# A change to a kernel

A Trainium2 kernel in raw Bass. Each change is traced through the code before it is run; then its result is given, and at the end why.

## The inputs

From the reference program:

~~~python
D_MODEL = 1024
BATCH = 1
SEQ = 256
DEPTH = 1
SB_HEADS = 8
SB_HEAD_DIM = 64
SB_WIDTH = SB_HEADS * SB_HEAD_DIM
SB_BLOCK = 128
POOL_WINDOWS = (2, 4, 8, 16)
POOL_GROUPS = 4
POOL_GROUP_DIM = 64
POOL_WIDTH = POOL_GROUPS * POOL_GROUP_DIM
GM_GROUPS = 4
GM_GROUP_DIM = 64
GM_WIDTH = GM_GROUPS * GM_GROUP_DIM
GM_CHUNK = 128
N_BRANCH = 3
D_FF = 4 * D_MODEL
RMS_EPS = 1e-6
IN_SIZES = (SB_WIDTH, SB_WIDTH, SB_WIDTH, POOL_WIDTH, GM_WIDTH, GM_WIDTH, N_BRANCH * D_MODEL)
D_IN = sum(IN_SIZES)
IN_SPLITS = tuple(int(s) for s in np.cumsum(IN_SIZES)[:-1])
DEPTH_2 = 2
N_MIXERS = 2
N_CONV_LAYERS = (DEPTH_2 + 1) // 2
N_ATTN_LAYERS = DEPTH_2 // 2
N_HEADS = 16
HEAD_DIM = D_MODEL // N_HEADS
MOBA_BLOCK = 256
MOBA_TOP_K = 3
Q_CHUNK = 64
CONV_WIDTH = 31
D_FF_2 = 4 * D_MODEL
N_MOD = 6
EPS = 1e-6
_drawn_inputs = setup_inputs
def setup_inputs(seed=0):
    out = dict(first_inputs(seed))
    for name, value in second_inputs(seed + 1).items():
        if name != "x":
            out[name + "_2"] = value
    return out
def setup_inputs(seed=0):
    import zlib
    import numpy as np
    out = dict(_drawn_inputs(seed))
    spreads = {}
    factors = {'gm_gain': 4.664,
     'b_spatial': 3.01,
     'mix_norm_g_2': 3.805,
     'conv_b_in_2': 8.0,
     'conv_dw_b_2': 8.0,
     'conv_ln_g_2': 4.692,
     'conv_ln_b_2': 8.0,
     'conv_b_out_2': 8.0,
     'attn_q_norm_g_2': 8.0,
     'attn_k_norm_g_2': 8.0}
    for name, (base, spread) in spreads.items():
        noise = np.random.default_rng([zlib.crc32(name.encode()), seed]).standard_normal(out[name].shape)
        drawn = base * np.exp(spread * noise) if base else spread * noise
        out[name] = __import__('jax').numpy.asarray(drawn.astype(out[name].dtype))
    for name, factor in factors.items():
        out[name] = (out[name] * factor).astype(out[name].dtype)
    return out
~~~

## The kernel

This version passes the check below. Parts that the changes do not touch are left out, as marked.

~~~python
from contextlib import ExitStack
import numpy as np
import concourse.bass as bass
from concourse import mybir
ALU = mybir.AluOpType
ACT = mybir.ActivationFunctionType
AX = mybir.AxisListType
F32 = mybir.dt.float32
F32R = mybir.dt.float32r
I32 = mybir.dt.int32
P = 128
SEQ = 256
TT = SEQ // P
D = 1024
KT = D // P
# ... lines 16 to 20 left out
SB_HEADS = 8
AT_HEADS = 16
TAPS = 31
PAD = TAPS - 1
SCALE = HD ** -0.5
NEG = -1e30
FAR = -3e37
WINDOWS = (2, 4, 8, 16)
U_Q, U_K, U_V, U_PU, U_GV, U_GATE = 0, 2, 4, 6, 8, 9
U_BR = 21
U_OUT = 25
U_MLP = (29, 73, 121)
U_CIN, U_COUT = 61, 69
U_QKV, U_WO = 105, 117
N_UNITS = 153
C_ID, C_ONE, C_TRI, C_M01, C_KEEP, C_NEG, C_DIST, C_SEL, C_END = 0, 128, 256, 384, 512, 640, 768, 1152, 1184
PARAMS = {}
_at = 0
for _name, _n in (("g_mix_pre", 8), ("g_ff_pre", 8), ("mix_g", 16), ("mlp_g", 16), ("conv_b_in", 16),
                  ("conv_dw_b", 8), ("conv_ln_g", 8), ("conv_ln_b", 8), ("pool_scale", 2), ("c", 8)):
    PARAMS[_name] = (_at, _n)
    _at += _n
N_MISC = _at
PARAMS["ada_b"] = (128, 96)
TAP_GROUPS = 8
CH = 32
STRIPS = P // CH
# ... lines 48 to 53 stand in the diff
    c = np.zeros((P, C_END), np.float32)
    i = np.arange(P)
    c[:, C_ID:C_ID + P] = np.eye(P)
    c[:, C_ONE:C_ONE + P] = 1.0
    c[:, C_TRI:C_TRI + P] = i[:, None] > i[None, :]
    c[:, C_M01:C_M01 + P] = i[:, None] < i[None, :]
    c[:, C_KEEP:C_KEEP + P] = i[:, None] <= i[None, :]
    c[:, C_NEG:C_NEG + P] = np.where(i[:, None] < i[None, :], 0.0, NEG)
    near = np.where(i[None, :] <= i[:, None], i[None, :] - i[:, None], FAR)
    c[:, C_DIST:C_DIST + P] = near
    c[:, C_DIST + P:C_DIST + 2 * P] = i[None, :] - i[:, None] - P
    c[:, C_DIST + 2 * P:C_SEL] = near
    c[:, C_SEL:] = i[:, None] % CH == np.arange(CH)[None, :]
    inv = np.zeros((P, 2, SEQ), np.float32)
    t = np.arange(SEQ) + 1.0
    for g, w in enumerate(WINDOWS):
        inv[HD * (g % 2):HD * (g % 2) + HD, g // 2] = 1.0 / np.minimum(t, float(w))
    return c, inv.reshape(P, 2 * SEQ)
def build_kernel(nc, x, w_in, w_pool, pool_scale, gm_gain, w_spatial, b_spatial, w_br_sb, w_br_pool,
                 w_br_gm, w_out, g_mix_pre, g_mix_post, g_ff_pre, g_ff_post, w_ff_in, w_ff_out,
                 c_2, ada_w_2, ada_b_2, mix_norm_g_2, mlp_norm_g_2, conv_w_in_2, conv_b_in_2,
                 conv_dw_2, conv_dw_b_2, conv_ln_g_2, conv_ln_b_2, conv_w_out_2, conv_b_out_2,
                 attn_w_qkv_2, attn_q_norm_g_2, attn_k_norm_g_2, attn_w_o_2, mlp_w1_2, mlp_w2_2,
                 consts, inv_count, out):
    ctx = ExitStack()
    with ctx:
        size = [(nc.sbuf_base + 63) // 64 * 64]
# ... lines 81 to 97 left out
        hTh = place("hTh", [P, KT, SEQ], F32R)
        hTl = place("hTl", [P, KT, SEQ], F32R)
        hid_area = area("hid", 16384)
        cst = place("cst", [P, C_END])
        pcol = place("pcol", [P, N_PCOL])
        modT = place("modT", [P, 96])
        cond = place("cond", [P, 16])
        stat = place("stat", [P, 352])
        zero_r = place("zero_r", [P, P], F32R)
        qk_gain = place("qk_gain", [P, 2])
        ada_area = area("ada", 16384)
        row_area = area("rows", 12288)
        acc_area = area("acc", 2048)
        big = area("big", 33600)
        assert size[0] <= nc.sbuf_usable_end
        hidh = hid_area("hidh", 0, [P, 8, SEQ], F32R)
        hidl = hid_area("hidl", 8192, [P, 8, SEQ], F32R)
        ada_raw = ada_area("ada_raw", 0, [P, 2, 4, 512])
        ada_acc = acc_area("ada_acc", 0, [P, 512])
        pool_mean = acc_area("pool_mean", 0, [P, 2, SEQ])
        row_a = row_area("row_a", 0, [P, D])
        row_b = row_area("row_b", 4096, [P, D])
        row_c = row_area("row_c", 8192, [P, D])
        junk_act = big("junk_act", 1024, [P, TT, 2, 512])
        junk_dve = big("junk_dve", 9216, [P, 512])
        row_s = big("row_s", 11264, [P, SEQ])
        y_tmp = big("y_tmp", 12288, [P, D])
        relu = big("relu", 16384, [P, 4 * SEQ])
        sqr = big("sqr", 20480, [P, 4 * SEQ])
# ... lines 127 to 133 stand in the diff
        kT = big("kT", 28672, [P, 4, SEQ])
        gv_sq = big("gv_sq", 16384, [P, SEQ])
        gm_row = big("gm_row", 20480, [P, SEQ])
        vS = ada_area("vS", 0, [P, TT, 512])
        sbt = ada_area("sbt", 4096, [P, 2, 3, 384])
        gt = ada_area("gt", 4096, [P, 3, 512])
        gv = ada_area("gv", 13312, [P, TT, SEQ])
        wpd = big("wpd", 21504, [P, 2, P])
        wsT = row_area("wsT", 0, [P, 4, P])
        pp = row_area("pp", 2048, [P, 2, 16 + SEQ])
        pa = row_area("pa", 4224, [P, 2, 16 + SEQ])
        pb = row_area("pb", 6400, [P, 2, 16 + SEQ])
        gu = row_area("gu", 8576, [P, 2, SEQ])
        bsp = row_area("bsp", 10624, [P, 2, P])
        inv = big("inv", 22528, [P, 2, SEQ])
        u_pad = big("u_pad", 0, [P, 2, 2, U_COLS])
        taps4 = big("taps4", 4608, [P, 3, 2, STRIPS, REP_COLS])
        cmean = big("cmean", 32064, [P, SEQ])
        cacc = hid_area("cacc", 0, [P, KT, SEQ])
        cxc = hid_area("cxc", 8192, [P, KT, SEQ])
        cvar = hid_area("cvar", 14336, [P, SEQ])
        ctmp = hid_area("ctmp", 15360, [P, SEQ])
        csg = row_area("csg", 4096, [P, 2, 2, SEQ])
        cshift = row_area("cshift", 4096, [P, SEQ])
        crstd = row_area("crstd", 5120, [P, SEQ])
        dw_sel = ada_area("dw_sel", 8192, [P, 2, TAP_GROUPS, STRIPS, CH])
        mid_acc = [hid_area("mid_acc0", 8192, [P, 512]), ada_acc]
        Qs = big("Qs", 0, [P, TT, D])
        Ks = big("Ks", 8192, [P, TT, D])
        Vs = big("Vs", 16384, [P, TT, D])
        aS = hid_area("aS", 0, [P, 4, 2, 384])
        aT = big("aT", 24576, [P, 2, 2, 384])
        qT2 = ada_area("qT2", 0, [P, KT, SEQ])
        kT2 = ada_area("kT2", 8192, [P, KT, SEQ])
        ps = ctx.enter_context(nc.psum_tensor("ps", [P, 8, 512], F32))
        ident = cst[:, C_ID:C_ID + P]
# ... lines 170 to 176 left out
        def par(name, j=0, n=1):
            at = PARAMS[name][0] + j
            return pcol[:, at:at + n]
# ... lines 180 to 205 left out
        dve_chain = sem("dve_chain")
# ... lines 207 to 259 left out
        glu_sig = sem("glu_sig")
        u_ok = sem("u_ok")
        dw_in = sem("dw_in")
# ... lines 263 to 265 left out
        sel_made = sem("sel_made")
        conv_pe = sem("conv_pe")
# ... lines 268 to 315 left out
        def load(sp, n, src, j=None):
# ... lines 317 to 323 left out
        def unit_w(pe, u, j, act_h, act_l, k0, bank, first, nk=4):
# ... lines 325 to 328 left out
            for k4 in range(0, nk, 4):
                for ct in range(UNIT // nk // P):
                    o = ps[:, bank + ct // 2, (ct % 2) * SEQ:(ct % 2 + 1) * SEQ]
                    c = slice(ct * P, (ct + 1) * P)
                    for k in range(k4, k4 + 4):
                        mm(pe, o, wh[:, k, c], act_h[:, k0 + k], first and k == 0 and ct % 2 == 0)
# ... lines 335 to 378 left out
        def unit_x(pe, u, j, act_h, act_l, k0, outs, first, nk=4, cols=512, final=False, need=None, tail=None):
# ... lines 380 to 392 left out
            if tail is not None:
                products(outs(0, 0), 0, slice(0, cols), first).then_inc(tile0_done, 1)
                products(outs(1, 0)[:, 0:SEQ], 1, slice(0, SEQ), first).then_inc(tile1_half, 1)
# ... lines 396 to 398 left out
            for tt in range(TT):
                for c in range(parts):
                    last = products(outs(tt, c), tt, slice(c * cols, (c + 1) * cols), first,
# ... lines 402 to 436 left out
        def x_transposes(pe, norm, ks, tt):
            for k in ks:
                o = tr_bank(k, NORM_BANKS[norm])[:, tt * P:(tt + 1) * P]
                last = nc.tensor.transpose(o, X[:, tt, k * P:(k + 1) * P], ident)
                if k % 2 and tt == TT - 1:
                    last.then_inc(tr_done, 1)
        def row_of_rstd(pe, norm):
            pe.wait_ge(rstd_ok, norm + 1)
            for tt in range(TT):
                last = nc.tensor.matmul(ps[:, ROW_BANK[norm], tt * P:(tt + 1) * P],
                                        rstd_col(0, tt).broadcast_to([P, P]), ident, start=True, stop=True)
# ... lines 448 to 476 left out
        def hT_act(act, norm, bias=None):
# ... lines 478 to 480 left out
            for k in range(KT):
                if norm == 0 and 1 <= k < KT - 1:
# ... lines 483 to 493 left out
        def hT_dve(dve, norm, b, scale, bias=None):
# ... lines 495 to 500 left out
            for kk in range(KT):
                k = kk + 1
                if k < KT:
# ... lines 504 to 506 left out
                dve.wait_ge(whole_made, 8 * norm + kk + 1)
                dve.wait_ge(hT_hi, 8 * b + kk + 1)
                if bias is None:
                    ins = nc.vector.tensor_tensor(hTl[:, kk], whole[:, kk], hTh[:, kk].bitcast(F32),
                                                  ALU.subtract)
                else:
                    ins = nc.vector.scalar_tensor_tensor(out=hTl[:, kk], in0=whole[:, kk], scalar=bias(kk),
                                                         in1=hTh[:, kk].bitcast(F32), op0=ALU.add,
                                                         op1=ALU.subtract)
                ins.then_inc(hT_lo, 1)
                if norm == 0 and k < KT:
                    first_lo_dve(dve, k)
        links = {"dve": 0, "act": 0, "pool": 0}
        def link(dve, ins):
            links["dve"] += 1
            ins.then_inc(dve_chain, 1)
            dve.wait_ge(dve_chain, links["dve"])
# ... lines 524 to 531 left out
        def rsqrt(dve, y, ss, v, a, n, ss2=None):
            if ss2 is None:
                link(dve, nc.vector.tensor_scalar(a, ss, 1.0 / n, EPS, ALU.mult, ALU.add))
            else:
                link(dve, nc.vector.scalar_tensor_tensor(out=a, in0=ss, scalar=EPS, in1=ss2, op0=ALU.add,
                                                         op1=ALU.add))
# ... lines 538 to 541 left out
            link(dve, nc.vector.tensor_scalar(y.bitcast(I32), y.bitcast(I32), -1.0, RSQRT_MAGIC,
                                              ALU.mult, ALU.add))
            for _ in range(3):
                link(dve, nc.vector.tensor_tensor(a, y, y, ALU.mult))
                link(dve, nc.vector.tensor_tensor(a, a, v, ALU.mult))
                link(dve, nc.vector.scalar_tensor_tensor(out=y, in0=a, scalar=1.5, in1=y, op0=ALU.add,
# ... lines 548 to 570 left out
        def first_sum_dve(dve, post, tt):
            nc.vector.tensor_scalar(first_col(post, tt), ss_col(post, 0, tt), EPS, None,
                                    ALU.add).then_inc(first_sums, 1)
# ... lines 574 to 576 left out
        def half_mean_dve(dve, root, post, tt):
            dve.wait_ge(first_sums, root + tt + 1)
            link(dve, nc.vector.tensor_scalar(half_col(post, tt), ss_col(post, 1, tt), first_col(post, tt), -0.5,
                                              ALU.add, ALU.mult))
        def newton_dve(dve, root, post, tt):
# ... lines 582 to 586 left out
            link(dve, nc.vector.scalar_tensor_tensor(out=y, in0=a, scalar=1.5, in1=y, op0=ALU.add, op1=ALU.mult))
# ... lines 588 to 629 left out
        def norm_dve(dve, norm, scale=None, between=lambda: None, scales=lambda: None):
# ... lines 631 to 641 left out
            else:
                dve.wait_ge(ss_act, SS_BEFORE[norm] + 4)
                dve.wait_ge(first_sums, root + 1)
                nc.vector.scalar_tensor_tensor(out=first_col(0, 1), in0=ss_col(0, 0, 1), scalar=EPS,
                                               in1=PART_SS, op0=ALU.add, op1=ALU.add).then_inc(first_sums, 1)
# ... lines 647 to 651 left out
            link(dve, nc.vector.tensor_tensor(v, ss_col(0, 1, 0, TT), first_col(0, 0, TT), ALU.add))
# ... lines 653 to 660 left out
            nc.vector.scalar_tensor_tensor(out=y, in0=a, scalar=1.5, in1=y, op0=ALU.add,
# ... lines 662 to 664 left out
        def stay_warm(n, bank=7, by=None):
            for _ in range(n):
                nc.tensor.matmul(ps[:, bank, 0:P], ident if by is None else by, ident if by is None else by,
                                 start=True, stop=True)
        def norm_pe(pe, norm, between=None):
            early, late = range(KT // 2), range(KT // 2, KT)
            if norm == 0:
                for tt in range(TT):
                    pe.wait_ge(x_in[tt], 16)
                    x_transposes(pe, norm, range(KT), tt)
# ... lines 675 to 724 left out
        def post_dve(dve, which, last, row):
# ... lines 726 to 729 left out
            def update(tt, c, done):
                x = halves(X, tt)[c]
                nc.vector.scalar_tensor_tensor(out=x, in0=y_half(tt, c), scalar=rstd_col(1, tt), in1=x,
                                               op0=ALU.mult, op1=ALU.add).then_inc(done, 1)
# ... lines 734 to 749 left out
        def gated_dve(dve, which, last, row, scale=None, base=0, between=lambda: None):
            for tt, c in QUARTERS[:3]:
# ... lines 752 to 754 left out
                nc.vector.tensor_tensor(x, x, y, ALU.add).then_inc((x_half, x_ver)[c], 1)
# ... lines 756 to 761 left out
            nc.vector.tensor_tensor(x, x, y, ALU.add).then_inc(x_part, 1)
# ... lines 763 to 766 left out
            nc.vector.tensor_tensor(x, x, y, ALU.add).then_inc(x_ver, 1)
# ... lines 768 to 778 left out
        def keep_row(dve, number, biases, row, half):
# ... lines 780 to 782 left out
            nc.vector.tensor_tensor(r, ps[:, 7], r, ALU.add).then_inc(ada_kept, 1)
# ... lines 784 to 789 left out
        def keep_four(dve):
            dve.wait_ge(ada_cols, FOUR + 1)
            nc.vector.tensor_tensor(modT[:, 0:16], ps[:, 7, 0:16], ada_bT[:, 0:16], ALU.add).then_inc(ada_kept, 1)
# ... lines 793 to 795 left out
        def mlp_pe(pe, m):
# ... lines 797 to 804 left out
            def first(u, j, kept):
# ... lines 806 to 816 left out
            def two_chunks(i, sums):
                n, s = 8 * i + (u0 + 2), u0 + 2
                first(n, s, 2 * i + (7 * m + 1))
# ... lines 820 to 822 left out
                first(n + 4, s + 4, 2 * i + (7 * m + 2))
# ... lines 824 to 834 left out
            first(n, n, 7 * m + 7)
# ... lines 836 to 909 left out
        def ada_half(dve, number, h, rows, acc):
            for k in range(4):
# ... lines 912 to 915 left out
                else:
                    dve.wait_ge(ada_step, step)
                    ins = nc.vector.scalar_tensor_tensor(out=acc, in0=w, scalar=s, in1=acc,
                                                         op0=ALU.mult, op1=ALU.add)
# ... lines 920 to 923 left out
        def ada_keep(dve, chunk, bank=6):
# ... lines 925 to 927 left out
            nc.vector.tensor_tensor(modT[:, at], ps[:, bank, 0:4], ada_bT[:, at], ALU.add).then_inc(ada_kept, 1)
# ... lines 929 to 976 left out
        def mlp_sp(sp, m, w1, w2, ada_free):
            u0 = U_MLP[m]
            v1, v2 = rows3(w1), rows3(w2)
            def first(n, j, c, h):
                load(sp, n, v1[:, 4 * h:4 * h + 4, bass.ds(c * 512, 512)], j)
            def second(n, j, c, h):
                load(sp, n, v2[:, bass.ds(c * 4, 4), h * 512:h * 512 + 512], j)
            for h in range(2):
                first(u0 + h, u0 + h, 0, h)
            sp.wait_ge(*ada_free)
            if m == 1:
                sp.wait_ge(ada_step, 8 + 8 * MID_PAST)
            for h in range(2):
                ada_load(sp, ADA_HEAD[m], h)
            for h in range(2):
                first(u0 + 2 + h, u0 + 2 + h, 1, h)
            for h in range(2):
                second(u0 + 4 + h, u0 + 4 + h, 0, h)
            def two_chunks(i):
                n, s = 8 * i + (u0 + 6), u0 + 6
                for j in range(8):
                    c = 2 * i + (2, 1, 3, 2)[j // 2]
                    (first, second)[j // 2 % 2](n + j, s + j, c, j % 2)
                    if m < 2 and j % 2 == 0:
                        ada_load(sp, ada_loop(m, i)[j // 4], j // 2 % 2)
            with nc.sync.Fori(0, 2, 1) as i:
                two_chunks(i)
            two_chunks(2)
            for h in range(2):
                second(u0 + 30 + h, u0 + 30 + h, 7, h)
                ada_load(sp, ADA_TAIL[m], h)
        ada_bT = par("ada_b", 0, 96)
        qsq = big("qsq", 24576, [P, TT, 512])
# ... lines 1010 to 1019 left out
        PAR_SRC = (("g_mix_pre", g_mix_pre), ("g_ff_pre", g_ff_pre), ("mix_g", mix_norm_g_2),
                   ("mlp_g", mlp_norm_g_2), ("conv_b_in", conv_b_in_2), ("conv_dw_b", conv_dw_b_2),
# ... lines 1022 to 1046 left out
        def parameters_in(eng, which, landed):
            for name, src in which:
                at, n = PARAMS[name]
# ... lines 1050 to 1057 left out
        def _(sp):
# ... lines 1059 to 1077 left out
            for c in range(4):
                for h in range(2):
                    if c == 0 and h == 0:
# ... lines 1081 to 1084 left out
                        continue
                    load(sp, 2 * c + h, win[:, 4 * h:4 * h + 4, 512 * c:512 * c + 512])
                    if 2 * c + h == 1:
                        sp.dma_start(cst[:, P:C_END], consts[:, P:C_END]).then_inc(cst_in, 16)
                    if 2 * c + h == 3:
                        parameter_loads()
                    elif 2 * c + h >= 5:
                        half = 2 * c + h - 5
                        ada_load(sp, ADA_IN[half // 2], half % 2)
            load(sp, U_GV, win[:, :, 2048:2304])
            for c in range(6):
                for h in range(2):
                    n = 2304 + 512 * c
                    load(sp, U_GATE + 2 * c + h, win[:, 4 * h:4 * h + 4, n:n + 512])
                    if c == 0 and h == 0:
                        ada_load(sp, ADA_IN[1], 1)
                    if c == 0 and h == 1:
                        misc_loads()
            load(sp, U_BR, rows3(w_br_pool[0]))
            load(sp, U_BR + 1, rows3(w_br_gm[0]))
            for c in range(2):
                load(sp, U_BR + 2 + c, rows3(w_br_sb[0])[:, :, 512 * c:512 * c + 512])
            def square(first, w):
                for c in range(2):
                    for h in range(2):
                        load(sp, first + 2 * c + h, rows3(w)[:, 4 * h:4 * h + 4, 512 * c:512 * c + 512])
            square(U_OUT, w_out[0])
            sp.wait_ge(z_done, SB_HEADS)
            for q in range(TAP_GROUPS):
                n = min(4, TAPS - 4 * q)
# ... lines 1115 to 1120 stand in the diff
                     rows3(conv_w_in_2[0])[:, :, D * h + SEQ * c:D * h + SEQ * c + SEQ])
            def cout(c, h):
                load(sp, U_COUT + 2 * h + c, rows3(conv_w_out_2[0])[:, 4 * h:4 * h + 4, 512 * c:512 * c + 512])
            def spread(c):
                sp.wait_ge(u_ok, 2 * c + 2)
                if c == 3:
                    sp.wait_ge(conv_pe, 2)
                for j in range(STRIPS):
                    for t in range(4):
                        sp.dma_start(taps4[CH * t:CH * t + CH, c % 3, :, j, :],
                                     u_pad[CH * j:CH * j + CH, c % 2, :, t:t + REP_COLS]).then_inc(
                                         taps_landed[c % 3], 16)
            for c in range(4):
                for h in range(2):
                    cin(c, h)
                    if c == 1:
                        ada_load(sp, ADA_LAST[0], h)
            spread(0)
            for c in range(2):
                cout(c, 0)
            spread(1)
            for c in range(2):
# ... lines 1143 to 1149 stand in the diff
                         rows3(attn_w_qkv_2[0])[:, 4 * h:4 * h + 4, 512 * c:512 * c + 512])
                    if c == 1:
                        ada_load(sp, ADA_LAST[1], h)
            for h in range(2):
                for c in range(2):
                    load(sp, U_WO + 2 * h + c, rows3(attn_w_o_2[0])[:, 4 * h:4 * h + 4, 512 * c:512 * c + 512])
            mlp_sp(sp, 2, mlp_w1_2[1], mlp_w2_2[1], (s_z, AT_HEADS))
            for tt in range(TT):
                sp.wait_ge(x_ver, 2 * 5 + tt + 1)
                sp.dma_start(out[0, tt * P:(tt + 1) * P, :], X[:, tt]).then_inc(out_sem, 16)
            sp.wait_ge(out_sem, 32)
        @block.tensor
        def _(pe):
            pe.wait_ge(zero_ok, 1)
            stay_warm(8, 2, zero_r[:].bitcast(F32))
            pe.wait_ge(ident_in, 16)
            def first_parameters():
                parameters_landed(pe)
                nc.tensor.transpose(ps[:, 0, 0:N_MISC], prow[0:N_MISC, 0],
                                    ident[0:N_MISC, 0:N_MISC]).then_inc(par_tr, 1)
            norm_pe(pe, 0, first_parameters)
            def other_parameters():
                pe.wait_ge(par_in[1], 16 * N_PAR_DMAS[1])
                nc.tensor.transpose(ps[:, 7, 0:96], prow[0:96, 1], ident[0:96, 0:96])
                for g in range(4):
                    last = nc.tensor.transpose(ps[:, 6, g * P:(g + 1) * P], wsrow[:, g], ident)
                last.then_inc(par_tr, 1)
            for c, bank in ((0, 0), (1, 2)):
                if c == 0:
# ... lines 1179 to 1182 left out
                    continue
# ... lines 1184 to 1262 left out
            def merged_transposes(c):
                pe.wait_ge(merged, 2 * c + 2)
                for tt in range(TT):
                    for k in range(4 * c, 4 * c + 4):
                        last = nc.tensor.transpose(tr_bank(k)[:, tt * P:(tt + 1) * P],
                                                   gate[:, c, tt, (k % 4) * P:(k % 4 + 1) * P], ident)
                        if tt and k % 2:
                            last.then_inc(tr_done, 1)
            pe.wait_ge(pool_gated, 1)
            branch_tile(pe, 0, 0)
            branch_tile(pe, 0, 1)
            pe.wait_ge(pool_gated, 2)
            branch_tile(pe, 1, 0)
            merged_transposes(0)
            branch_tile(pe, 1, 1)
            def square(first, b, between):
                for c in range(2):
                    if c:
                        between()
                    for h in range(2):
                        if c == 0:
                            unit_x_by_k(pe, first + h, 4 * h, lambda tt: y_bank(tt, 0), b,
                                        (lambda: None) if h else (lambda: merged_transposes(1)))
                            continue
                        unit_x(pe, first + 2 * c + h, None, hTh, hTl, 4 * h,
                               lambda tt, _, c=c: y_bank(tt, c), h == 0, final=h == 1)
            def square_by_rows(first, b):
                for h in range(2):
                    for c in range(2):
                        unit_x(pe, first + 2 * h + c, None, hTh, hTl, 4 * h,
# ... lines 1293 to 1301 stand in the diff
            norm_pe(pe, 1)
            mlp_pe(pe, 0)
            def conv_in(c):
                if c >= 2:
                    pe.wait_ge(u_ok, 2 * (c - 1))
                units = [U_CIN + 2 * c + h for h in range(2)]
                if c == 0:
                    unit_w_by_k(pe, units, 0, [cin_bank(c), cin_bank(c) + 1], 3, nk=8)
                    return
                for h in range(2):
                    unit_w(pe, units[h], None, hTh, hTl, 0, cin_bank(c) + h, True, nk=8)
# ... lines 1313 to 1323 stand in the diff
                    pe.wait_ge(cs_xc, k + 1)
                    mm(pe, ps[:, 4, 0:SEQ], ones, cacc[:, k], k == 0)
                for k in (2 * c, 2 * c + 1):
                    pe.wait_ge(cs_sq, k + 1)
                    last = mm(pe, ps[:, 4, SEQ:2 * SEQ], ones, cxc[:, k])
                return last
            norm_pe(pe, 2)
            conv_in(0)
            conv_in(1)
            conv_in(2)
            ada_sum(pe, ADA_MID[0][0], mid_acc[0], 7)
            conv(0)
            conv_in(3)
            pe.wait_ge(conv_kept, 2)
            for k in range(2):
                last = mm(pe, ps[:, 4, 0:SEQ], ones, cacc[:, k], k == 0)
            last.then_inc(first_sum, 1)
            conv(1)
            pe.wait_ge(first_mean, 1)
            moments(0)
            conv(2)
            moments(1)
            pe.wait_ge(ada_kept, event(ADA_MID[0][0]) + 2)
            conv(3)
            moments(2)
            moments(3).then_inc(cs_sum, 1)
            ada_sum(pe, ADA_MID[1][0], mid_acc[1], 7)
# ... lines 1351 to 1355 left out
            def qkv(c, between=lambda: None):
                if 2 <= c < 4:
                    pe.wait_ge(qk_kept, c - 1)
                for h in range(2):
                    if c == 0:
                        unit_x_by_k(pe, U_QKV + h, 4 * h, lambda tt: ps[:, tt], 6)
                        continue
# ... lines 1363 to 1366 left out
            def unit_tile(u, tt, k0, o, first, need=None):
# ... lines 1368 to 1371 left out
                for k in range(4):
                    if need is not None:
                        pe.wait_ge(hT_lo, need + k0 + k + 1)
                    mm(pe, o, hTh[:, k0 + k, t], wh[:, k], first and k == 0)
# ... lines 1376 to 1379 left out
            def qk_transposes(src, which):
                pe.wait_ge(qk_n, which + 1)
                for f in range(4):
                    for k in (2 * f, 2 * f + 1):
                        for tt in range(TT):
                            at = (k % 2) * SEQ + tt * P
                            last = nc.tensor.transpose(ps[:, QK_BANK[which][f], at:at + P],
                                                       src[:, tt, k * P:(k + 1) * P], ident)
# ... lines 1388 to 1414 left out
            def pair_transposes(k):
# ... lines 1416 to 1418 left out
                for i in range(2):
                    for q in range(3):
                        c = slice(q * P, (q + 1) * P)
                        last = nc.tensor.transpose(ps[:, 2 + i, c], aS[:, k % 4, i, c], ident)
# ... lines 1423 to 1460 left out
        def _(act):
# ... lines 1462 to 1467 left out
            nc.scalar.activation(cond[:, 8:16], par("c", 0, 8), ACT.Sigmoid).then_inc(cond_sig, 1)
# ... lines 1469 to 1505 left out
            for s in range(12):
                if s == 10:
                    act.wait_ge(mix_done, 1)
                    for k in range(2):
                        nc.scalar.activation(hidh[:, 4 + k], ps[:, 5, k * SEQ:(k + 1) * SEQ], ACT.Copy,
                                             scale=par("pool_scale", k)).then_inc(o_hi, 1)
# ... lines 1512 to 1551 left out
            for c in range(4):
                act_step(act, U_CIN + 2 * c)
                act.wait_ge(used, U_CIN + 2 * c + 2)
                for i in range(2):
                    if c >= 2:
                        act.wait_ge(u_ok, 2 * (c - 2) + i + 1)
                    nc.scalar.activation(csg[:, c % 2, i], ps[:, cin_bank(c) + 1, i * SEQ:(i + 1) * SEQ],
                                         ACT.Sigmoid, bias=par("conv_b_in", 8 + 2 * c + i)).then_inc(glu_sig, 1)
                act_step(act, U_CIN + 2 * c + 1)
                if c == 2:
                    act.wait_ge(conv_pe, 2)
                    for k in range(2):
                        nc.scalar.activation(cacc[:, k], ps[:, 4, k * SEQ:(k + 1) * SEQ], ACT.Identity,
                                             bias=par("conv_dw_b", k)).then_inc(conv_kept, 1)
# ... lines 1566 to 1568 left out
            for k in range(KT):
                act.wait_ge(cs_xc, k + 1)
                nc.scalar.activation(cxc[:, k], cacc[:, k], ACT.Square).then_inc(cs_sq, 1)
# ... lines 1572 to 1579 left out
            for k in range(KT + 1):
                if k < KT:
                    act.wait_ge(cs_ln, k + 1)
                    nc.scalar.activation(cxc[:, k], cxc[:, k], ACT.Silu,
                                         bias=par("conv_ln_b", k)).then_inc(cs_y, 1)
# ... lines 1585 to 1651 left out
        def _(dve):
# ... lines 1653 to 1659 left out
            first_scaled(dve, 0, lambda k: par("g_mix_pre", k))
            hT_dve(dve, 0, 0, lambda k: par("g_mix_pre", k))
# ... lines 1662 to 1664 left out
            link(dve, nc.vector.tensor_tensor(cond[:, 0:8], cond[:, 8:16], par("c", 0, 8), ALU.mult))
# ... lines 1666 to 1699 left out
            def log_not(h):
# ... lines 1701 to 1713 left out
                link(dve, nc.vector.scalar_tensor_tensor(out=t3, in0=z, scalar=SCALE, in1=t2,
                                                         op0=ALU.mult, op1=ALU.add))
                link(dve, nc.vector.tensor_tensor(diagonals(t3), diagonals(t3), n2, ALU.add))
            for s in range(12):
                dve_step(dve, U_GATE + s)
                if 1 <= s < SB_HEADS + 1:
# ... lines 1720 to 1722 left out
                    nc.vector.tensor_tensor(t3, t3, ps[:, 6, 0:384], ALU.add).then_inc(arg_done, 1)
# ... lines 1724 to 1732 left out
                if s == 9:
                    dve.wait_ge(mix_done, 2)
                    for i in range(2):
                        o = gt[:, 0, i * SEQ:(i + 1) * SEQ].rearrange("p (t n) -> p t n", t=TT)
                        m = ps[:, 6, i * SEQ:(i + 1) * SEQ].rearrange("p (t n) -> p t n", t=TT)
                        link(dve, nc.vector.tensor_tensor(o, m, bsp[:, i:i + 1].broadcast_to([P, TT, P]),
                                                          ALU.add))
                    nc.vector.tensor_tensor(gt[:, 0], gt[:, 0], gu[:].rearrange("p k n -> p (k n)"),
                                            ALU.mult).then_inc(o_val, 1)
                    for k in range(2):
                        dve.wait_ge(o_hi, 6)
                        nc.vector.scalar_tensor_tensor(out=hidl[:, 4 + k], in0=ps[:, 5, k * SEQ:(k + 1) * SEQ],
                                                       scalar=par("pool_scale", k), in1=hidh[:, 4 + k].bitcast(F32),
# ... lines 1746 to 1757 left out
            for c in range(2):
                for tt in range(TT):
                    dve.wait_ge(*((br_tile, 2 * c + tt + 1) if 2 * c + tt < 3 else (used, U_BR + 2)))
                    g, sum_ = gate[:, 4 + c, tt], gate[:, 2 + c, tt]
                    link(dve, nc.vector.tensor_tensor(g, g, ps[:, 2 * c + tt], ALU.mult))
                    dve.wait_ge(pool_gated, c + 1)
                    nc.vector.tensor_tensor(sum_, sum_, g, ALU.add).then_inc(two_merged, 1)
            dve_step(dve, U_BR)
            def last_branch(c, tt):
                dve.wait_ge(*((sb_tile, c + 1) if tt == 0 else (used, U_BR + 3 + c)))
                dve.wait_ge(gate_sig, 2 + c + 1)
                g = gate[:, c, tt]
                link(dve, nc.vector.tensor_tensor(g, g, ps[:, 4 + 2 * c + tt], ALU.mult))
                dve.wait_ge(two_merged, 2 * c + tt + 1)
                nc.vector.tensor_tensor(g, g, gate[:, 2 + c, tt], ALU.add).then_inc(merged, 1)
            last_branch(0, 0)
            last_branch(0, 1)
            dve_step(dve, U_BR + 1)
            last_branch(1, 0)
            merged_dve(dve, 1, 0)
            last_branch(1, 1)
            dve_step(dve, U_BR + 2)
            merged_dve(dve, 1, 1)
            dve_step(dve, U_BR + 3)
            for h in range(2):
                ada_unit(dve, ADA_HEAD[0][0], h)
# ... lines 1784 to 1789 stand in the diff
            dve.wait_ge(row_a_in, 16)
            post_dve(dve, 0, U_OUT + 3, row_a)
            norm_dve(dve, 1, lambda k: par("g_ff_pre", k), lambda: ada_keep(dve, ADA_HEAD[0], 7))
            hT_dve(dve, 1, 2, lambda k: par("g_ff_pre", k))
            late_steps(dve, U_OUT + 3)
            mlp_dve(dve, 0)
            dve.wait_ge(row_b_in, 16)
            def mod_scales(layer, vec):
                sc = (layer * 6 + vec + 1) * 8
                g = par("mix_g" if vec == 0 else "mlp_g", 8 * layer, 8)
                link(dve, nc.vector.scalar_tensor_tensor(out=modT[:, sc:sc + 8], in0=modT[:, sc:sc + 8],
                                                         scalar=1.0, in1=g, op0=ALU.add, op1=ALU.mult))
                dve_inc(mod_ok)
            def mod_hT(norm, b, layer, vec, last):
                hT_dve(dve, norm, b, lambda k: mod_scale(layer, vec, k), lambda k: mod_shift(layer, vec, k))
                late_steps(dve, last)
            def first_scales():
                keep_four(dve)
                mod_scales(0, 0)
            post_dve(dve, 1, U_MLP[0] + 31, row_b)
            norm_dve(dve, 2, lambda k: mod_scale(0, 0, k), scales=first_scales)
            mod_hT(2, 3, 0, 0, U_MLP[0] + 31)
            dve.wait_ge(tr_done, 16)
            link(dve, nc.vector.memset(u_pad[:, :, :, 0:PAD], 0.0))
            link(dve, nc.vector.memset(u_pad[:, :, :, PAD + SEQ:], 0.0))
            def glu(c):
                if c >= 2:
                    dve.wait_ge(*taps_in(c - 2))
                for i in range(2):
                    dve.wait_ge(glu_sig, 2 * c + i + 1)
                    nc.vector.scalar_tensor_tensor(
                        out=u_pad[:, c % 2, i, PAD:PAD + SEQ],
# ... lines 1822 to 1841 stand in the diff
                        op1=ALU.subtract).then_inc(cs_xc, 1)
                if k == 1:
                    mid_unit(dve, 1, 1)
            dve.wait_ge(cs_sum, 1)
            nc.vector.tensor_scalar(cvar[:], ps[:, 4, SEQ:2 * SEQ], 1.0 / D, EPS, ALU.mult,
                                    ALU.add).then_inc(var_ok, 1)
            dve.wait_ge(var_ok, 1)
            dve.wait_ge(shift_ok, 1)
            nc.vector.tensor_tensor(cvar[:], cvar[:], ctmp[:], ALU.subtract).then_inc(var_ok, 1)
            dve.wait_ge(shift_ok, 2)
            for k in range(2):
                nc.vector.tensor_tensor(cacc[:, k], cacc[:, k], cshift[:], ALU.subtract).then_inc(cs_xc, 1)
            dve.wait_ge(var_ok, 2)
            dve.wait_ge(ln_guess, 1)
            link(dve, nc.vector.tensor_tensor(ctmp[:], crstd[:], crstd[:], ALU.mult))
            link(dve, nc.vector.scalar_tensor_tensor(out=ctmp[:], in0=ctmp[:], scalar=-0.5, in1=cvar[:],
                                                     op0=ALU.mult, op1=ALU.mult))
            link(dve, nc.vector.scalar_tensor_tensor(out=crstd[:], in0=ctmp[:], scalar=1.5, in1=crstd[:],
                                                     op0=ALU.add, op1=ALU.mult))
            for k in range(KT + 2):
                if k < KT:
                    if k + 2 < KT:
                        nc.vector.tensor_tensor(cacc[:, k + 2], cacc[:, k + 2], cshift[:],
                                                ALU.subtract).then_inc(cs_xc, 1)
                    dve.wait_ge(cs_xc, KT + k + 1)
                    nc.vector.scalar_tensor_tensor(out=cxc[:, k], in0=cacc[:, k],
                                                   scalar=par("conv_ln_g", k), in1=crstd[:],
# ... lines 1869 to 1886 left out
            for c in range(4):
# ... lines 1888 to 1890 left out
                nc.vector.tensor_reduce(stat[:, 64 + 16 * c:80 + 16 * c].rearrange("p (t h) -> p t h", t=TT),
                                        qsq[:].rearrange("p t (h d) -> p t h d", d=HD), AX.X,
                                        ALU.add).then_inc(qk_ss, 1)
# ... lines 1894 to 1913 left out
            def pair_arguments(s):
                if s >= 4:
                    dve.wait_ge(s_tr, s - 3)
                for i in range(2):
                    dve.wait_ge(s_z, 2 * s + i + 1)
                    slope = float(np.float32(2.0 ** (-8.0 * (2 * s + i + 1) / AT_HEADS))) / SCALE
                    nc.vector.scalar_tensor_tensor(out=aS[:, s % 4, i], in0=dist, scalar=slope,
                                                   in1=ps[:, 5 + 2 * i, 0:384],
                                                   op0=ALU.mult, op1=ALU.add).then_inc(s_arg, 1)
# ... lines 1923 to 1953 left out
        def _(pool):
            nc.gpsimd.memset(zero_r[:].bitcast(F32), 0.0).then_inc(zero_ok, 1)
            parameters_in(pool, PAR_SRC[5:], par_in_pool)
            nc.gpsimd.memset(pp[:, :, 0:16], 0.0)
            link_pool(pool, nc.gpsimd.memset(wpd[:], 0.0))
            nc.gpsimd.sem_inc(pad_ok, 1)
            pool.wait_ge(p_kept, 1)
            pool.wait_ge(misc_in, 16 * N_MISC_DMAS)
            pool.wait_ge(ada_kept, 2 + 1)
            src = pp
            for g, w in enumerate(WINDOWS):
                dst, at = (pa, pb)[g % 2], w - 1
                link_pool(pool, nc.gpsimd.tensor_tensor(dst[:, :, at:], src[:, :, at:],
                                                        src[:, :, at - w // 2:16 + SEQ - w // 2], ALU.add))
                r = slice(HD * (g % 2), HD * (g % 2) + HD)
                link_pool(pool, nc.gpsimd.tensor_tensor(pool_mean[r, g // 2], dst[r, g // 2, 16:],
                                                        inv[r, g // 2], ALU.mult))
                src = dst
            nc.gpsimd.tensor_tensor(pp[:, :, 16:], pool_mean[:], pp[:, :, 16:],
                                    ALU.subtract).then_inc(pool_in, 1)
            pool.wait_ge(o_lo, 8)
            pool.dma_start(row_a[:], row(g_mix_post[0])).then_inc(row_a_in, 16)
            pool.dma_start(row_b[:], row(g_ff_post[0])).then_inc(row_b_in, 16)
            pool.dma_start(row_c[:], row(conv_b_out_2[0])).then_inc(row_c_in, 16)
            pool.wait_ge(x_ver, 2)
            bias_row(pool, 0, row_a, 0, 2)
            mlp_pool(pool, 0)
            pool.wait_ge(dw_ok, 1)
            mid_load(pool, 0, 0)
# ... lines 1983 to 1993 stand in the diff
            mid_load(pool, 1, 0)
# ... lines 1995 to 2002 stand in the diff
            link_pool(pool, nc.gpsimd.tensor_tensor(row_c[:], row_c[:], row_a[:], ALU.mult))
            for tt in range(TT):
                link_pool(pool, nc.gpsimd.tensor_tensor(X[:, tt], X[:, tt], row_c[:], ALU.add))
            nc.gpsimd.sem_inc(pool_x, 1)
            pool.wait_ge(cs_ln, KT)
            bias_row(pool, 1, row_b, 0, 5)
            pool.wait_ge(x_ver, 6)
            bias_row(pool, 2, row_a, 1, 2)
            mlp_pool(pool, 1)
            pool.wait_ge(x_ver, 8)
            bias_row(pool, 3, row_b, 1, 5)
            for k in range(PAIRS):
                pool.wait_ge(s_recip, k + 1)
                for j, c in enumerate(query_tiles):
                    a = aS[:, k % 4, :, c]
                    y = s_col(k, 12 + 2 * j, 2).unsqueeze(2).broadcast_to([P, 2, c.stop - c.start])
                    nc.gpsimd.tensor_tensor(a, a, y, ALU.mult).then_inc(s_p, 1)
            mlp_pool(pool, 2)
_INS = ["x", "w_in", "w_pool", "pool_scale", "gm_gain", "w_spatial", "b_spatial", "w_br_sb", "w_br_pool",
        "w_br_gm", "w_out", "g_mix_pre", "g_mix_post", "g_ff_pre", "g_ff_post", "w_ff_in", "w_ff_out",
        "c_2", "ada_w_2", "ada_b_2", "mix_norm_g_2", "mlp_norm_g_2", "conv_w_in_2", "conv_b_in_2",
        "conv_dw_2", "conv_dw_b_2", "conv_ln_g_2", "conv_ln_b_2", "conv_w_out_2", "conv_b_out_2",
        "attn_w_qkv_2", "attn_q_norm_g_2", "attn_k_norm_g_2", "attn_w_o_2", "mlp_w1_2", "mlp_w2_2"]
def kernel(**inputs):
    import concourse.bacc as bacc
    from concourse.bass_utils import run_bass_kernel_spmd
# ... lines 2029 to 2041 left out
~~~

## The check

Each version is built for the chip and then run in the instruction-level simulator with its race detector on. The run must end, and the outputs must be finite and agree with the reference within bounds. A version can fail by a data race, a semaphore race, a deadlock, NaN or inf, wrong values, a read of memory that it has not written, or a refusal by the build. The simulator fills memory that was never written with NaN and refuses most reads of bytes that still belong to an earlier tile. The race detector takes semaphore waits and drains, with what follows from them, as order. Queue order serves between TensorE's matmuls and transposes, except in the row-tile case below; on another engine it does not order a compute instruction's write after an earlier compute instruction's read, whatever the distance. It also counts as data races, when nothing orders them, two engines on one PSUM bank and 32-partition quadrant, reads included; two matmuls from different row tiles of one tiling mode into one bank and quadrant; and two Pool instructions in which different Q7 cores both read or both write the same 16 partitions, the cores being counted from each operand's start partition. A wait on an engine's compute instruction covers its earlier compute instructions. Most reads of SBUF or PSUM bytes last written under another tensor's name are refused, padding included.

## Change 1, to the kernel above

~~~diff
--- before.py
+++ after.py
@@ -48,6 +48,9 @@
 N_CH = D // CH
 PARAMS["conv_dw"] = (256, TAP_GROUPS * N_CH)
 N_PCOL = 256 + TAP_GROUPS * N_CH
+PARAMS["vector_dw"] = (224, TAPS)
+K_VECTOR = 4
+K_TENSOR = (0, 1, 2, 3, 5, 6, 7)
 U_COLS = PAD + SEQ + 2
 REP_COLS = 4 * (TAP_GROUPS - 1) + SEQ
 def shape_constants():
@@ -127,7 +130,7 @@
         whole = big("whole", 24576, [P, KT, SEQ])
         ada_four = big("ada_four", 24576, [P, 4 * 512])
         prow = big("prow", 16384, [P, 2, P])
-        dwrow = big("dwrow", 24576, [P, 2, P])
+        dwrow = big("dwrow", 24576, [P, 3, P])
         wsrow = big("wsrow", 18432, [P, 4, P])
         gate = big("gate", 0, [P, 6, TT, 512])
         qT = big("qT", 24576, [P, 4, SEQ])
@@ -1115,6 +1118,7 @@
                 r = CH * (q % 4)
                 sp.dma_start(dwrow[r:r + CH, q // 4, 0:CH * n].rearrange("g (s c) -> g s c", c=CH),
                              conv_dw_2[0, 4 * q:4 * q + n].rearrange("s (g c) -> g s c", c=CH)).then_inc(dw_in, 16)
+            sp.dma_start(dwrow[0:TAPS, 2], conv_dw_2[0, :, P * K_VECTOR:P * K_VECTOR + P]).then_inc(dw_in, 16)
             mlp_sp(sp, 0, w_ff_in[0], w_ff_out[0], (o_lo, 8))
             def cin(c, h):
                 load(sp, U_CIN + 2 * c + h,
@@ -1143,7 +1147,7 @@
                 cout(c, 1)
             spread(2)
             spread(3)
-            mlp_sp(sp, 1, mlp_w1_2[0], mlp_w2_2[0], (conv_pe, KT))
+            mlp_sp(sp, 1, mlp_w1_2[0], mlp_w2_2[0], (conv_pe, len(K_TENSOR)))
             for c in range(6):
                 for h in range(2):
                     load(sp, U_QKV + 2 * c + h,
@@ -1293,9 +1297,10 @@
                                lambda tt, _, c=c: y_bank(tt, c), h == 0, need=8 * b if c == 0 else None,
                                tail=TAIL_BANK[2] if c == 1 and h == 1 else None)
             def conv_taps():
-                pe.wait_ge(dw_in, 16 * TAP_GROUPS)
+                pe.wait_ge(dw_in, 16 * TAP_GROUPS + 16)
                 for g in range(2):
-                    last = nc.tensor.transpose(ps[:, 6, g * P:(g + 1) * P], dwrow[:, g], ident)
+                    nc.tensor.transpose(ps[:, 6, g * P:(g + 1) * P], dwrow[:, g], ident)
+                last = nc.tensor.transpose(ps[:, 6, 2 * P:2 * P + TAPS], dwrow[0:TAPS, 2], ident[0:TAPS, 0:TAPS])
                 last.then_inc(dw_tr, 1)
             square(U_OUT, 1, conv_taps)
             pe.wait_ge(dw_ok, 1)
@@ -1313,11 +1318,14 @@
             def conv(c):
                 pe.wait_ge(*taps_in(c))
                 for kk in range(2):
-                    pe.wait_ge(sel_made, 2 * c + kk + 1)
+                    if 2 * c + kk == K_VECTOR:
+                        continue
+                    n = K_TENSOR.index(2 * c + kk)
+                    pe.wait_ge(sel_made, n + 1)
                     for q in range(TAP_GROUPS):
                         for j in range(STRIPS):
                             last = mm(pe, ps[CH * j:CH * j + CH, 4 + c, kk * SEQ:(kk + 1) * SEQ],
-                                      dw_sel[:, kk, q, j], taps4[:, c % 3, kk, j, 4 * q:4 * q + SEQ], q == 0)
+                                      dw_sel[:, n % 2, q, j], taps4[:, c % 3, kk, j, 4 * q:4 * q + SEQ], q == 0)
                     last.then_inc(conv_pe, 1)
             def moments(c):
                 for k in (2 * c, 2 * c + 1):
@@ -1784,6 +1792,7 @@
                 dve_step(dve, U_OUT + h)
             dve.wait_ge(dw_tr, 1)
             at, n = PARAMS["conv_dw"]
+            nc.vector.tensor_copy(par("vector_dw", 0, TAPS), ps[:, 6, n:n + TAPS])
             link(dve, nc.vector.tensor_copy(pcol[:, at:at + n], ps[:, 6, 0:n]))
             no_tap = CH * (TAPS % 4)
             nc.vector.memset(pcol[no_tap:P, at + n - N_CH:at + n], 0.0).then_inc(dw_ok, 1)
@@ -1822,20 +1831,36 @@
                         in0=ps[:, cin_bank(c), i * SEQ:(i + 1) * SEQ],
                         scalar=par("conv_b_in", 2 * c + i), in1=csg[:, c % 2, i], op0=ALU.add,
                         op1=ALU.mult).then_inc(u_ok, 1)
+            def vector_taps(first, past):
+                k = K_VECTOR
+                dve.wait_ge(u_ok, k + 1)
+                for s in range(first, past):
+                    x, ws = u_pad[:, k // 2 % 2, k % 2, s:s + SEQ], par("vector_dw", s)
+                    if s == 0:
+                        link(dve, nc.vector.tensor_scalar(cacc[:, k], x, ws, par("conv_dw_b", k), ALU.mult, ALU.add))
+                    else:
+                        link(dve, nc.vector.scalar_tensor_tensor(out=cacc[:, k], in0=x, scalar=ws, in1=cacc[:, k],
+                                                                 op0=ALU.mult, op1=ALU.add))
             for c in range(CHUNKS):
                 dve_step(dve, U_CIN + 2 * c)
+                if c == 3:
+                    vector_taps(16, 20)
                 glu(c)
+                if c == 2:
+                    vector_taps(0, 6)
                 dve_step(dve, U_CIN + 2 * c + 1)
                 if c < 3:
                     mid_unit(dve, c // 2, c % 2)
                 if c == 2:
                     ada_keep(dve, ADA_MID[0], 7)
+                    vector_taps(6, 16)
+            vector_taps(20, TAPS)
             dve.wait_ge(first_mean, 1)
             for k in range(KT):
-                if k < 2:
+                if k < 2 or k == K_VECTOR:
                     nc.vector.tensor_tensor(cacc[:, k], cacc[:, k], cmean[:], ALU.subtract).then_inc(cs_xc, 1)
                 else:
-                    dve.wait_ge(conv_pe, 2 * (k // 2) + 2)
+                    dve.wait_ge(conv_pe, sum(n // 2 <= k // 2 for n in K_TENSOR))
                     nc.vector.scalar_tensor_tensor(
                         out=cacc[:, k], in0=ps[:, 4 + k // 2, (k % 2) * SEQ:(k % 2 + 1) * SEQ],
                         scalar=par("conv_dw_b", k), in1=cmean[:], op0=ALU.add,
@@ -1983,11 +2008,12 @@
             pool.wait_ge(ada_step, STEPS_BEFORE_MID)
             dw = par("conv_dw", 0, TAP_GROUPS * N_CH).rearrange("p (q g) -> p q g", q=TAP_GROUPS)
             s4 = sel.unsqueeze(1).unsqueeze(1).broadcast_to([P, TAP_GROUPS, STRIPS, CH])
-            def stationaries(k):
-                if k >= 2:
-                    pool.wait_ge(conv_pe, k - 1)
+            def stationaries(n):
+                k = K_TENSOR[n]
+                if n >= 2:
+                    pool.wait_ge(conv_pe, n - 1)
                 w = dw[:, :, STRIPS * k:STRIPS * (k + 1)].unsqueeze(3).broadcast_to([P, TAP_GROUPS, STRIPS, CH])
-                nc.gpsimd.tensor_tensor(dw_sel[:, k % 2], s4, w, ALU.mult).then_inc(sel_made, 1)
+                nc.gpsimd.tensor_tensor(dw_sel[:, n % 2], s4, w, ALU.mult).then_inc(sel_made, 1)
             mid_load(pool, 0, 1)
             stationaries(0)
             stationaries(1)
@@ -1995,8 +2021,8 @@
             stationaries(2)
             stationaries(3)
             mid_load(pool, 1, 1)
-            for k in range(4, KT):
-                stationaries(k)
+            for n in range(4, len(K_TENSOR)):
+                stationaries(n)
             pool.wait_ge(ada_kept, event(8) + 2)
             pool.wait_ge(row_c_in, 16)
             pool.wait_ge(tr_done, 16)
~~~

### Trace

1. The diff by hunk.
   - Constants: `PARAMS["vector_dw"] = (224, 31)`, `K_VECTOR = 4`, `K_TENSOR` of seven entries.
   - `dwrow` grows from `[P, 2, P]` to `[P, 3, P]`, at `big` offset 24576.
   - One more DMA into `dwrow[0:31, 2]`, with `dw_in` +16.
   - `mlp_sp(sp, 1, ...)` waits `conv_pe` 7 instead of 8.
   - PE `conv_taps`: a higher `dw_in` wait, and a third transpose into bank 6, columns 256..286.
   - PE `conv`: k=4 is skipped; `sel_made` and the `dw_sel` slot are counted by n.
   - DVE: a copy of bank 6 columns into `pcol`.
   - DVE: `vector_taps` in four parts, k=4 joins the subtract branch, and the `conv_pe` waits are recounted.
   - Pool: `stationaries(n)` over seven entries.

2. Columns of `pcol`. `ada_b` is (128, 96), so it ends at 224. `vector_dw` takes 224..254. `N_CH` is 1024/32 = 32, so `conv_dw` takes 256..511. The new columns lie in a gap that `N_PCOL` = 512 already covers, so `pcol` does not grow.

3. `dwrow` space. It now spans bytes 24576..26111 of `big` (33600 bytes). The added 512 bytes lie inside `whole[:, 1]`, `ada_four` and `qT`, and `gate` ends exactly at 24576. Is anything there live when the DMA lands? SP has passed `sp.wait_ge(z_done, SB_HEADS)`, after the eight heads' scores, which are what `qT` feeds. Norm 0's `whole` is older. Norm 1's `whole` follows `norm_pe(pe, 1)`, which comes on PE after `square` and so after the dw transposes; PE matmuls complete in program order. The write of `ada_four` is left out; any write of its first 2 KiB covers the old and the new `dwrow` bytes alike. No overlap appears.

4. Count on `dw_in`. Eight DMAs add 128 and the ninth makes 144; the wait is `16 * TAP_GROUPS + 16` = 144. The Trainium skill warns that an intermediate value of a semaphore shared by DMAs proves nothing, but this wait takes the full total, so all nine have landed.

5. The third transpose. The input `dwrow[0:TAPS, 2]` is 31 partitions by 128, written whole by the DMA under the name `dwrow`; `ident[0:31, 0:31]` matches; the output is `[128, 31]` at columns 256..286 of bank 6. The source `conv_dw_2[0, :, 512:640]` is 31 by 128, so the result has channel on the partition and tap on the column, as a per-partition scalar needs. Could the 31-row operand, a 32-row tile, break order with the two 128-row transposes, now that the increment sits on it? There is only one instruction of the small tile here, hence no pair of row tiles in one tiling mode. The Trainium skill's tensor page states that matmuls complete in program order, and the check lets a wait cover earlier instructions. `dw_tr` therefore covers all three.

6. The DVE copy. `n` is 256, so `ps[:, 6, 256:287]` is exactly the new output. It follows `dve.wait_ge(dw_tr, 1)`. The next instruction is linked: its increment of `dve_chain` and the wait cover the unlinked copy before it. PE reuses bank 6 only past `pe.wait_ge(dw_ok, 1)`, attached to the later memset. Both the scalar reads and the bank are ordered.

7. PE `conv` and Pool `stationaries`, by hand.
   - n=0 and n=1 fill slots 0 and 1 with no wait.
   - n=2 waits `conv_pe` 1, which k=0's end gives, and refills slot 0.
   - n=4 is k=5: it waits `conv_pe` 3, the end of k=2, which used slot 0. PE for k=5 waits `sel_made` 5 and reads slot 4 % 2 = 0.
   - n=6 is k=7: it waits `conv_pe` 5, the end of k=5, slot 0.
   - Seven `sel_made` and seven `conv_pe` increments result.

   `taps4[:, c % 3, kk]` keeps kk as the real position, so k=5 reads kk=1 of slot 2, correctly. `last` is always set before `then_inc`, since skipped trips leave by `continue`.

8. Other `conv_pe` waits. `spread(3)` waits 2, the end of chunk 0, which owns `taps4` slot 0: unchanged in meaning. ACT's `conv_pe` 2 likewise. `mlp_sp` waits 7, the end of every read of `dw_sel`, and 7 is reachable. In the DVE loop, k=2,3 give a sum of 4, k=5 gives 5, k=6,7 give 7. At 5, PE has finished all of bank 6; at 4, all of bank 5. No bank is read while PE still writes it.

9. `vector_taps` data. k=4 gives `u_pad[:, 0, 0, s:s + 256]`: chunk 2, slot 0, i=0. Is this slot overwritten before tap 30? `glu(3)` writes slot 1 and there is no chunk 4, so it stays. s=30 reads columns 30..285, PAD + SEQ = 286, so no column past the data is touched; s=0 starts in the memset pad. `dve.wait_ge(u_ok, 5)` is met by `glu(2)`, issued just before on DVE itself, and its first increment is number 5. The parts 0..5, 6..15, 16..19 and 20..30 cover 31 taps once each.

10. Arithmetic. The tensor path has tap 4q+t at offset 4q+t; the vector path has tap s at offset s, the same. Tap 0 adds `par("conv_dw_b", 4)`; later taps accumulate in fp32. The subtract branch then removes `cmean`, matching `ps + bias - cmean` on the other tiles. `first_sum` still uses only k=0 and 1, which are tensor tiles.

11. `cacc[:, 4]` is now written earlier, at hid bytes 4096..5119. `hidh` of the first MLP shared them; DVE has passed `post_dve(dve, 1, U_MLP[0] + 31, row_b)`, behind the MLP's output. `mid_acc0` starts at 8192. Each tap is linked, so every in-place read follows a wait on the previous write. Operands all start at partition 0 in SBUF, and the two pointer scalars are both fp32.

12. Could the added DVE work close a cycle? Inside `vector_taps` the only waits are on DVE's own chain and own `u_ok`. PE's `moments(2)` waits `cs_xc` 5 and 6; k=4 needs only `first_mean`, already passed, and k=5 needs `conv_pe` 5, issued by PE before `moments(1)`. `moments(1)` waits `cs_xc` 4, from k=3, needing `conv_pe` 4 from `conv(1)`. PE's wait on `ada_kept` before `conv(3)` is served by the `ada_keep` in trip c=2. The chain runs forward only.

13. Weighing. No fault survives. The riskiest new access is the early, repeated in-place write of `cacc[:, 4]` from `u_pad` slot 0; the `link` on each tap and `dve.wait_ge(u_ok, k + 1)` close it. Residual doubt lies in left-out users of `conv_pe` or of the `big` area. The forecast is a pass.

Verdict before the run: it passes the check (chance of passing: 85 in 100).

### Result

The version passed the check.

## Why change 1 passed

A near version failed with a data race:

~~~text
RaceCondition: Single-core race (core 0)
READ(u_pad_98) without proper synchronization with prior op WRITE(u_pad_98) which is DVE instruction #413, but this READ is only synchronized with DVE instructions through #410.
[cut]
~~~

From that version to this one:

~~~diff
--- before.py
+++ after.py
@@ -1834,4 +1834,5 @@
             def vector_taps(first, past):
                 k = K_VECTOR
+                dve.wait_ge(u_ok, k + 1)
                 for s in range(first, past):
                     x, ws = u_pad[:, k // 2 % 2, k % 2, s:s + SEQ], par("vector_dw", s)
~~~

The place most easily broken is the first read of `u_pad[:, 0, 0, s:s + SEQ]` in `vector_taps`. `glu(2)` writes that slot on the same engine, immediately before `vector_taps(0, 6)`, and its writes carry only `.then_inc(u_ok, 1)`; they are not linked. DVE queue order does not make the later read safe: the Trainium skill's VectorE page says that the pipeline drain does not protect a same-engine read-after-write, and the checker takes waits as order.

`dve.wait_ge(u_ok, k + 1)` waits for 5, which is the i=0 write of chunk 2: two increments from each of chunks 0 and 1, then one. That is exactly the slot that tap 0 reads.

The near version differs by this line alone. Its message reports a read of `u_pad_98` not ordered after a DVE write, instruction #413, while the reader is synchronised with DVE only through #410. The likely pair is tap 0 reading against the i=0 write of `glu(2)`; the message does not name the reader. After tap 0 each `link` waits for the instruction before it, and a wait covers earlier ones, so the later taps were not the exposed reads.

The trace in hindsight. The forecast was right. Step 9 decided it by quoting the wait and counting 5 as the first increment of `glu(2)`; step 13 named the same line among those that close the riskiest access. Step 11's claim that every in-place read of `cacc[:, 4]` follows a wait holds through `link`. Counts recomputed: 144 on `dw_in`, seven `sel_made`, `conv_pe` sums 4, 5 and 7, columns 30..285, 31 taps. Steps 3, 8 and 11 rested partly on left-out lines about other users of `big`, `conv_pe` and the hid area; the pass settles those doubts for the simulator only. A chip run of either version is not run.

To carry over. When a DVE loop is added that reads a buffer which the same engine wrote just before with only a semaphore increment attached, check that a wait that covers that write (on that semaphore at the count of that very write, or one from which its completion follows, such as a wait on a later DVE compute instruction) or an explicit drain precedes the first read.
